# A change to a kernel

A Trainium2 kernel in raw Bass. Each change is traced through the code before it is run; then its result is given, and at the end why.

## The inputs

From the reference program:

~~~python
D_MODEL = 2048
BATCH = 1
SEQ = 256
DEPTH = 1
CTX_LEN = 256
GRID_W = 64
ATTN_HEADS = 8
ATTN_HEAD_DIM = 64
ATTN_VALUE_DIM = 2 * ATTN_HEAD_DIM
ATTN_WIDTH = ATTN_HEADS * ATTN_VALUE_DIM
QK_WIDTH = 2 * ATTN_HEADS * ATTN_HEAD_DIM
ROPE_THETA = 10000.0
Q_BLOCK = 128
POOL_WINDOWS = (2, 4, 8, 16)
POOL_GROUPS = len(POOL_WINDOWS)
POOL_WIDTH = D_MODEL // 2
POOL_GROUP_DIM = POOL_WIDTH // POOL_GROUPS
N_BRANCHES = 2
D_FF = 4 * D_MODEL
EPS = 1e-6
Q_OFF = 0
K_OFF = Q_OFF + QK_WIDTH
V_OFF = K_OFF + QK_WIDTH
P_OFF = V_OFF + ATTN_WIDTH
G_OFF = P_OFF + POOL_WIDTH
IN_WIDTH = G_OFF + N_BRANCHES * D_MODEL
DEPTH_2 = 2
N_MIXERS = 3
HEAD_DIM = 64
ROPE_DIM = HEAD_DIM // 4
ROPE_THETA_2 = 500000.0
NORM_EPS = 1e-5
A_HEADS = D_MODEL // HEAD_DIM
A_KV_HEADS = A_HEADS // 8
A_GROUP = A_HEADS // A_KV_HEADS
A_WIDTH = A_HEADS * HEAD_DIM
A_KV_WIDTH = A_KV_HEADS * HEAD_DIM
A_IN = 2 * A_WIDTH + 2 * A_KV_WIDTH
A_WINDOW = 128
A_QBLOCK = 128
B_HEADS = D_MODEL // HEAD_DIM
def setup_inputs(seed=0):
    out = dict(first_inputs(seed))
    for name, value in second_inputs(seed + 1).items():
        if name != "x":
            out[name + "_2"] = value
    return out
def setup_inputs(seed=0):
    import zlib
    import numpy as np
    out = dict(_drawn_inputs(seed))
    spreads = {}
    factors = {'q_norm_w': 4.414,
     'k_norm_w': 3.638,
     'lambda_q1': 8.0,
     'lambda_q2': 3.935,
     'norm_w_2': 8.0,
     'final_norm_w_2': 2.784,
     'a_sinks_2': 8.0,
     'b_cmp_k_pos_2': 8.0,
     'b_cmp_k_w1_2': 3.632,
     'b_cmp_k_w2_2': 3.637,
     'b_cmp_v_pos_2': 6.603}
    for name, (base, spread) in spreads.items():
        noise = np.random.default_rng([zlib.crc32(name.encode()), seed]).standard_normal(out[name].shape)
        drawn = base * np.exp(spread * noise) if base else spread * noise
        out[name] = __import__('jax').numpy.asarray(drawn.astype(out[name].dtype))
    for name, factor in factors.items():
        out[name] = (out[name] * factor).astype(out[name].dtype)
    return out
~~~

## The kernel

This version passes the check below. Parts that the changes do not touch are left out, as marked.

~~~python
from contextlib import ExitStack
import concourse.bass as bass
import concourse.mybir as mybir
import numpy as np
F32, F32R, I32 = mybir.dt.float32, mybir.dt.float32r, mybir.dt.int32
ACT = mybir.ActivationFunctionType
ALU = mybir.AluOpType
AX = mybir.AxisListType
P = 128
D = 2048
KT = D // P
NW = 512
UK = 4
L = 256
T = L // P
HEADS1, VD = 8, 128
W1 = 1024
# ... lines 18 to 20 left out
KVG = 4
# ... lines 22 to 35 left out
FRONT_COLS = {"q": 0, "k": W1, "v": 2 * W1, "u": 3 * W1}
# ... lines 37 to 40 left out
BY_BLOCK = [(b, rows) for b, (name, _) in enumerate(FRONT) for rows in range(2 if name in "kv" else 1)]
# ... lines 42 to 83 left out
STEPS = {0: ("turn", "b_kc"), 2: ("hidden", 0), 4: ("turn_hidden", 0), 5: ("out", 0), 6: ("turn", "b_vc"),
         7: ("turn", "b_q0"), 8: ("hidden", 1), 9: ("turn", "b_q1"), 10: ("turn_hidden", 1), 11: ("out", 1),
         12: ("turn", "b_ks"), 13: ("norm", 1), 14: ("turn", "b_kw"), 15: ("turn", "b_q2")}
def plus(base, step, i):
    return base if i is None else base + step * i
def dit_kernel(nc, a, out):
    ctx = ExitStack()
    sb = lambda n, s, d=F32: ctx.enter_context(nc.sbuf_tensor(n, s, d))
    sem = lambda n: ctx.enter_context(nc.semaphore(n))
# ... lines 93 to 96 left out
    xhi = sb("xhi", [P, KT, L], F32R)
    xlo = sb("xlo", [P, KT, L], F32R)
    with nc.sbuf_tensor("hhi", [P, 8, L], F32R) as hhi, nc.sbuf_tensor("hlo", [P, 8, L], F32R) as hlo:
        pass
    qkv = sb("qkv", [P, 10240])
    with nc.sbuf_tensor("front", [P, 8192], F32), nc.sbuf_tensor("ghi", [P, KT, L], F32R) as ghi, \
            nc.sbuf_tensor("glo", [P, KT, L], F32R) as glo:
        pass
    with nc.sbuf_tensor("front2", [P, 12288], F32), nc.sbuf_tensor("chi", [P, 4, L], F32R) as chi, \
            nc.sbuf_tensor("clo", [P, 4, L], F32R) as clo:
        pass
    arena = sb("arena", [P, 16384])
    res, rows, big = arena[:, 0:4096], arena[:, 4096:8192], arena[:, 8192:16384]
    res3, rows3 = v3(res, D), v3(rows, D)
    ident = sb("ident", [P, P])
    cols1 = sb("cols1", [P, P])
    cols2 = sb("cols2", [P, V_END])
    modcol = sb("modcol", [P, 64])
    scale_x, shift_x = sb("scale_x", [P, KT]), sb("shift_x", [P, KT])
    sel = sb("sel", [P, P + 2])
    tab = sb("tab", [P, 768])
    sinks = sb("sinks", [P, 32])
    silu_c = sb("silu_c", [P, 2, KT])
# ... lines 120 to 125 left out
    modrow1 = big[:, 0:512]
# ... lines 127 to 138 left out
    qk6 = v3(qkv[:, 0:6144], W1)
    v1 = v3(qkv[:, 6144:10240], W1)
    u_rows = v3(big[:, 6144:8192], W1)
    front_out = {("q", 0): qk6[:, 0:2], ("k", 0): qk6[:, 2:4], ("k", 1): qk6[:, 4:6], ("v", 0): v1[:, 0:2], ("v", 1): v1[:, 2:4],
                 ("u", 0): u_rows}
    gates = v3(big, 2 * D)
    dT = v3(res[:, 2048:4096], L)
# ... lines 146 to 148 left out
    poolw = big[:, 6144:8192].rearrange("p (g c n) -> p g c n", g=4, c=2)
    cosw, sinw = v3(tab[:, 0:384], HD), v3(tab[:, 384:768], HD)
    heads = v3(res[:, 0:2048], L)
    prob = v3(rows[:, 0:1024], NW)
    probT = rows[:, 1792:2304]
    slab2 = v3(rows[:, 3072:3840], P)
    slab = v3(rows[:, 1024:1792], P)
    slabT = rows[:, 2304:3072]
    orow, osq = v3(rows[:, 3840:4096], VD), sb("osq", [P, VD])[:, :]
    upa, upb = v3(res[:, 0:1024], NW), v3(res[:, 1024:2048], NW)
    yacc = v3(big[:, 0:4096], D)
    gated_out = v3(qkv[:, 0:1024], NW)
    cond_sum, ones = qkv[:, 4096:6144], sel[:, 0:P]
    mix_tile = lambda kt: 2 * (kt // 4) + kt % 2 + 8 * (kt % 4 // 2)
    ga_b, gm_b = qkv[:, 4096:6144], qkv[:, 6144:8192]
    gate_sum = (qkv[:, 8192:8704], qkv[:, 8832:9344])
    hid = v3(rows[:, 0:2048], W1)
    q2, z2 = v3(big[:, 0:4096], D), v3(big[:, 4096:8192], D)
# ... lines 167 to 208 left out
    fin_w, fin_junk = qkv[:, 3072:5120], v3(qkv[:, 5120:9216], D)
    acc = ctx.enter_context(nc.psum_tensor("acc", [P, 4, NW], F32))
    turn = ctx.enter_context(nc.psum_tensor("turn", [P, 2, NW], F32))
    aux = ctx.enter_context(nc.psum_tensor("aux", [P, 2, NW], F32))
    aux_flat = aux[:, :, :].rearrange("p b n -> p (b n)")
    turn_flat = turn[:, :, :].rearrange("p b n -> p (b n)")
    raw_in = [sem(f"raw_in{i}") for i in range(4)]
    hi_ready, lo_ready = sem("hi_ready"), sem("lo_ready")
    units_used, cond_used, shared_done = sem("units_used"), sem("cond_used"), sem("shared_done")
    acc_freed = sem("acc_freed")
    turned = sem("turned")
    hi_rounded, xt_ready = sem("hi_rounded"), sem("xt_ready")
    act_chain, dve_chain = sem("act_chain"), sem("dve_chain")
    params_in, setup_turned, cols_ready = sem("params_in"), sem("setup_turned"), sem("cols_ready")
    silu_exp, modw_ready = sem("silu_exp"), sem("modw_ready")
    sumsq_ready, mean_ready, rstd_ready = sem("sumsq_ready"), sem("mean_ready"), sem("rstd_ready")
    normed = sem("normed")
    modcol_ready, modcol_taken = sem("modcol_ready"), sem("modcol_taken")
    modrow_ready, bias_in, c_in, rows_in = sem("modrow_ready"), sem("bias_in"), sem("c_in"), sem("rows_in")
    ctx_in, first_params_in, b_mod_in = sem("ctx_in"), sem("first_params_in"), sem("b_mod_in")
    cond_ready, lam_done, sin_arg, sin_done = sem("cond_ready"), sem("lam_done"), sem("sin_arg"), sem("sin_done")
    lam_sum, half_set = sem("lam_sum"), sem("half_set")
    pool_in, pooled, pooled_copied = sem("pool_in"), sem("pooled"), sem("pooled_copied")
    slab_ready, slab_turned, slabT_ready = sem("slab_ready"), sem("slab_turned"), sem("slabT_ready")
    scores1, max1, exp1, attn1 = sem("scores1"), sem("max1"), sem("exp1"), sem("attn1")
    attn_turned, attnT_ready, head_out, head_done = sem("attn_turned"), sem("attnT_ready"), sem("head_out"), sem("head_done")
    head_sq = sem("head_sq")
    cond_summed, norm_columns, norm_taken = sem("cond_summed"), sem("norm_columns"), sem("norm_taken")
    y_done, y_ready, head_turned, headT_ready, up_hi, up_ready = (sem(n) for n in (
        "y_done", "y_ready", "head_turned", "headT_ready", "up_hi", "up_ready"))
    first_rows_done, first_rows_added = sem("first_rows_done"), sem("first_rows_added")
    x_in = [sem(f"x_in{n}") for n in range(4)]
    squared, res_done, norm_ready = (sem(n) for n in ("squared", "res_done", "norm_ready"))
    ctx_cond_ready, x_scaled = sem("ctx_cond_ready"), sem("x_scaled")
    zeroed, q_roped, sinks_set = sem("zeroed"), sem("q_roped"), sem("sinks_set")
    gT_ready, gates_turned = sem("gT_ready"), sem("gates_turned")
    weighted, final_act, final_dve = sem("weighted"), sem("final_act"), sem("final_dve")
    masks_in, roped, dup_ready, norm_set = (sem(n) for n in ("masks_in", "roped", "dup_ready", "norm_set"))
    flat_turned, flat_copied, norm_turned, norm_copied = (sem(n) for n in (
        "flat_turned", "flat_copied", "norm_turned", "norm_copied"))
    scored, topped, sink_set, exped, weighed, summed, round_summed, taken, gate_tanh, o_ready, o_hi = (sem(n) for n in (
        "scored", "topped", "sink_set", "exped", "weighed", "summed", "round_summed", "taken", "gate_tanh", "o_ready", "o_hi"))
    probs_turned = sem("probs_turned0"), sem("probs_turned1")
    probsT_ready = sem("probsT_act"), sem("probsT_dve")
    cmp_scored, cmp_topped, cmp_exped, cmp_weighed, cmp_pT_ready, v_wide_ready = (sem(n) for n in (
        "cmp_scored", "cmp_topped", "cmp_exped", "cmp_weighed", "cmp_pT_ready", "v_wide_ready"))
    cmp_w_in, blk_ready, hid_ready = (sem(n) for n in ("cmp_w_in", "blk_ready", "hid_ready"))
    gelu_x, gelu_arg, gelu_tanh, gelu_done, hT_turned, hT_ready, cmp_out, cmp_stored = (sem(n) for n in (
        "gelu_x", "gelu_arg", "gelu_tanh", "gelu_done", "hT_turned", "hT_ready", "cmp_out", "cmp_stored"))
    gated, fin_in, out_sent = sem("gated"), sem("fin_in"), sem("out_sent")
# ... lines 259 to 270 left out
    def chained(eng, signal):
        count = [0, 0]
        def link(ins, i=None):
            count[0] += 1
            ins.then_inc(signal, 1)
            eng.wait_ge(signal, plus(count[0], count[1], i))
        def looped(per, turns):
            count[1] = per
            start = count[0]
            def end():
                assert count[0] - start == per, (count[0] - start, per)
                count[0], count[1] = start + per * turns, 0
# ... lines 283 to 286 left out
    def _(sp):
        count = {"load": 0, "plain": 0, "mod": 0, "sum": 0}
        def load(kind, src, narrow=False):
            n = count["load"]
            assert LOADS[n] == kind
            count["load"], count[kind] = n + 1, count[kind] + 1
            if n >= 4:
                before = LOADS[0:n - 3]
                if before[-1] == "plain":
                    sp.wait_ge(lo_ready, 2 * before.count("plain"))
                elif before[-1] == "mod":
                    sp.wait_ge(cond_used, before.count("mod"))
                else:
                    sp.wait_ge(cond_summed, before.count("sum"))
            to = raw[:, n % 4].rearrange("p k (c n) -> p (k c) n", n=P) if narrow else raw[:, n % 4]
            sp.dma_start(to, src.rearrange("(k p) n -> p k n", p=P)).then_inc(raw_in[n % 4], 16)
        def load_condition():
            k, b = count["mod"] % 4, count["mod"] // 4
            c0 = (0 if b % 2 else D) + b // 2 * NW
            load("mod", a["w_mod"][k * 512:(k + 1) * 512, c0:c0 + NW])
        def load_summed():
            k, b = count["sum"] % 4, count["sum"] // 4
            c0 = 3 * D + b * NW if b < 8 else (2 * D, 5 * D)[(b - 8) // 4] + b % 4 * NW
            load("sum", a["w_mod"][k * 512:(k + 1) * 512, c0:c0 + NW])
        def load_unit(src, narrow=False):
# ... lines 312 to 325 left out
        for c in range(CONDITIONS_FIRST):
            load_condition()
            if c == 3:
                sp.dma_start(res3, a["x"].rearrange("(t p) n -> p t n", p=P)).then_inc(rows_in, 16)
# ... lines 330 to 368 left out
    def _(pool):
# ... lines 370 to 385 left out
        for dst, src in first:
            pool.dma_start(dst, src).then_inc(first_params_in, 16)
# ... lines 388 to 398 left out
        for dst, src in small:
            slow = {"allow_slow_non_contiguous": True} if dst.dtype == I32 else {}
            pool.dma_start(dst, src, **slow).then_inc(params_in, 16)
# ... lines 402 to 413 left out
        pool.dma_start(ga_b, a["b_mod"][2 * D:3 * D].partition_broadcast(P)).then_inc(bias_in, 16)
        pool.wait_ge(acc_freed, GROUP["wo"])
        for n in range(4):
# ... lines 417 to 419 left out
            pool.dma_start(res3[:, :, cols], a["x"].rearrange("(t p) n -> p t n", p=P)[:, :, cols]).then_inc(x_in[n], 16)
# ... lines 421 to 424 left out
        pool.dma_start(gm_b, a["b_mod"][5 * D:6 * D].partition_broadcast(P)).then_inc(bias_in, 16)
        pool.dma_start(tab[:, 0:672], a["c_masks"]).then_inc(masks_in, 16)
        root(RMS["a"], 2)
        at = ATTN["a"]
# ... lines 429 to 455 left out
    def _(act):
# ... lines 457 to 474 left out
        def banks(g):
            return acc[:, 2 * (g % 2):2 * (g % 2) + 2, :]
        def build(g, k, dst, scale=None, shift=None, i=None, per=0):
            bank = turn[:, g % 2, :]
            act.wait_ge(turned, plus(g + 1, per, i))
            out2 = dst[:, k:k + 2, :].rearrange("p k n -> p (k n)")
            if scale is None:
                act.activation(out2, bank, ACT.Copy).then_inc(hi_rounded, 1)
            elif shift is None:
                for n in range(2):
                    ins = act.activation(dst[:, k + n, :], bank[:, n * L:(n + 1) * L], ACT.Copy, scale=scale(k + n))
                ins.then_inc(hi_rounded, 1)
            else:
                if g % 8 >= 2:
                    act.wait_ge(xt_ready, g - 1)
                for n in range(2):
                    ins = act.activation(mtmp[:, g % 2, n * L:(n + 1) * L], bank[:, n * L:(n + 1) * L],
# ... lines 492 to 494 left out
        act.dma_start(c_rows[0:16], a["c"].rearrange("(r n) -> r n", n=P)).then_inc(c_in, 16)
        act.dma_start(c_rows[16:32], a["c_ctx"].rearrange("(r n) -> r n", n=P)).then_inc(c_in, 16)
        act.dma_start(ident[:, :], a["c_ident"]).then_inc(c_in, 16)
# ... lines 498 to 500 left out
        act.wait_ge(setup_turned, 1)
        act.activation(cols1[:, 96:128], aux[:, 0, 0:32], ACT.Copy).then_inc(cols_ready, 1)
        act.wait_ge(cols_ready, 1)
        act.activation(silu_c[:, :, :].rearrange("p c k -> p (c k)"), cols1[:, 96:128], ACT.Silu).then_inc(silu_exp, 1)
        def first_squares(i):
            if i > 0:
                act.wait_ge(sumsq_ready, i)
            act.activation(junk, arena[:, i * D:(i + 1) * D], ACT.Square, accum_out=lam[:, 4 + i:5 + i]).then_inc(sumsq_ready, 1)
        act.wait_ge(rows_in, 16)
        for i in range(T):
            first_squares(i)
        def copy_front_condition(m):
            act.wait_ge(cond_used, 4 * m + 4)
            act.wait_ge(modcol_ready, 1 + m)
            act.activation(modrow1, aux[:, 0, :], ACT.Copy).then_inc(modrow_ready, 1)
        def front_build(n):
            quarter, rows, pair = n // 4, n // 2 % 2, n % 2
            scale, shift = ((scale_x, shift_x), (scale_ctx, shift_ctx))[rows]
            dst = (xhi[:, 4 * quarter + 2 * pair:4 * quarter + 2 * pair + 2, :], chi[:, 2 * pair:2 * pair + 2, :])[rows]
            act.wait_ge(turned, n + 1)
# ... lines 521 to 525 left out
            for c in range(2):
                kt = 4 * quarter + 2 * pair + c
                ins = act.activation(mtmp[:, n % 2, c * L:(c + 1) * L], turn[:, n % 2, c * L:(c + 1) * L], ACT.Identity,
# ... lines 529 to 534 left out
        def take_product(p):
            front_done(act, p)
            act.activation(front_destination(p), banks(p), ACT.Copy).then_inc(acc_freed, 1)
        copy_front_condition(0)
        act.wait_ge(setup_turned, 2)
        act.activation(cols1[:, 0:96], turn[:, 0, 0:96], ACT.Copy)
        act.activation(big[:, 2304:2688], turn[:, 1, 0:384], ACT.Copy)
        act.activation(sinks[:, :], turn[:, 1, 384:416], ACT.Copy)
        act.activation(cols2[:, :], turn[:, 0, P:P + V_END], ACT.Copy).then_inc(cols_ready, 1)
        copy_front_condition(1)
        split_halves(0, 1)
        round_scaled(0)
        round_scaled(1)
        split_halves(1, 3)
        for quarter in range(4):
            for b in range(8):
                u = 8 * quarter + b
                products = [12 * quarter + p for p, (c, _) in enumerate(FRONT_PRODUCTS[quarter]) if c == b]
# ... lines 553 to 567 left out
                if (quarter, b) == (0, 1):
                    act.wait_ge(ctx_in, 16)
                    for i in range(T, 2 * T):
                        first_squares(i)
# ... lines 572 to 582 left out
                if quarter == 3 and b in (3, 4):
                    for n in range(2 * (b - 3), 2 * (b - 3) + 2):
                        act.wait_ge(pooled, n + 1)
                        act.activation(dT[:, 2 * n:2 * n + 2, :].rearrange("p k n -> p (k n)"), turn[:, n % 2, :], ACT.Copy)\
                           .then_inc(pooled_copied, 1)
        u0, g0 = UNIT["att"], GROUP["att"]
        def copy_pool(g):
            act.wait_ge(y_done, g + 1)
            for d in range(2):
                ins = act.activation(dT[:, 2 * g + d, :], acc[:, 3, d * L:(d + 1) * L], ACT.Copy,
                                     scale=cols2[:, V_POOL + 2 * g + d:V_POOL + 2 * g + d + 1])
            ins.then_inc(y_ready, 1)
        def copy_head(h):
            act.wait_ge(head_turned, h + 1)
            act.activation(heads[:, h, :], aux[:, 1, 256:512], ACT.Copy, scale=cols2[:, V_SUBLN:V_SUBLN + 1]).then_inc(headT_ready, 1)
        def round_up(g):
            src = dT[:, 2 * g:2 * g + 2, :] if g < 4 else heads[:, 2 * g - 8:2 * g - 6, :]
# ... lines 600 to 604 left out
            act.activation(xhi[:, 2 * g:2 * g + 2, :], src, ACT.Copy).then_inc(up_hi, 1)
        for h in range(HEADS1):
            act.wait_ge(slab_turned, 1 + (h + 1))
            act.activation(slabT, aux_flat[:, 0:768], ACT.Copy).then_inc(slabT_ready, 1)
            def exponentials(t):
                act.wait_ge(max1, plus(t + 1, T, h))
                for c in range(2):
                    ins = act.activation(prob[:, c, :], turn[:, c, :], ACT.Exp, scale=HD ** -0.5,
                                         bias=lam[:, c:c + 1], accum_out=lam[:, 2 + c:3 + c])
                ins.then_inc(exp1, 1)
            def copy_probs(t):
                act.wait_ge(attn_turned, plus(t + 1, T, h))
                act.activation(probT, aux[:, 0, :], ACT.Copy).then_inc(attnT_ready, 1)
            def copy_output(t):
                act.wait_ge(head_out, plus(t + 1, T, h))
                act.activation(orow[:, t, :], acc[:, 2, 0:VD], ACT.Copy).then_inc(head_sq, 1)
# ... lines 621 to 693 left out
        def quarter(e, u0, b0, loads=16):
            def relu(n):
                group_done(u0 + 4 * n + 3, e, 16)
                act.activation(hid[:, :, n * NW:(n + 1) * NW], banks(n), ACT.Relu).then_inc(acc_freed, 1)
# ... lines 698 to 717 left out
        def mean_squares():
            for t in range(T):
                act.activation(rows3[:, t], res3[:, t], ACT.Square, accum_out=lam[:, 6 + t:7 + t]).then_inc(sumsq_ready, 1)
# ... lines 721 to 734 left out
        def copy_norm(n, at):
            act.wait_ge(norm_turned, n + 1)
            act.activation(at["norm"], aux[:, 1, 0:L], ACT.Copy).then_inc(norm_copied, 1)
# ... lines 738 to 758 left out
        def attention(name):
# ... lines 760 to 777 left out
            def copy_probs(q):
# ... lines 779 to 782 left out
                act.activation(at["probT"][q % 2][:, 0:2 * keys], turn[:, 0, 0:2 * keys], ACT.Copy).then_inc(probsT_ready[0], 1)
# ... lines 784 to 818 left out
        for n in range(4):
# ... lines 820 to 832 left out
            else:
                act.activation(gT, banks(g0 + 3)[:, 0, 0:L], ACT.Copy).then_inc(gT_ready, 1)
        def step(kind, n):
# ... lines 836 to 839 left out
            elif kind == "hidden":
                act.wait_ge(hid_ready, n + 1)
                act.activation(hx, aux[HD:HD + 60, 0, 0:256], ACT.Copy).then_inc(gelu_x, 1)
                act.wait_ge(gelu_arg, n + 1)
                act.activation(hy, hy, ACT.Tanh, scale=0.7978845608028654).then_inc(gelu_tanh, 1)
            elif kind == "turn_hidden":
                act.wait_ge(hT_turned, n + 1)
                if n == 0:
                    act.activation(hT, v3(aux[:, 1, 0:120], 60), ACT.Copy).then_inc(hT_ready, 1)
                else:
                    for k in range(2):
                        src = aux[:, 1, k * 60:(k + 1) * 60].rearrange("p (g n) -> p g n", g=KVG)
                        ins = act.activation(hT_wide[:, k, :].rearrange("p (g h n) -> p g h n", g=KVG, h=HG),
                                             src.unsqueeze(2).to_broadcast([P, KVG, HG, NC]), ACT.Copy)
                    ins.then_inc(hT_ready, 1)
            elif kind == "out":
                act.wait_ge(cmp_out, n + 1)
                if n == 0:
                    for c in range(2):
                        on = slice(c * HD, (c + 1) * HD)
                        ins = act.activation(kc_pair[on, :, c, :], aux[on, 0, 0:60].rearrange("p (g n) -> p g n", g=KVG), ACT.Copy)
                    ins.then_inc(cmp_stored, 1)
                else:
                    act.activation(v_all, aux[0:HG * NC, 0, 0:256], ACT.Copy).then_inc(cmp_stored, 1)
        for u in range(16):
            split(u0 + 13 + u + 2, 1)
            if u == 0:
                act.wait_ge(gates_turned, 1)
                scaled(gate_b, v3(banks(g0 + 3)[:, 1, 0:L], P)[:, :, 0:B_GATES], ACT.Sigmoid, norm).then_inc(acc_freed, 1)
# ... lines 869 to 878 left out
        for t in range(T):
# ... lines 880 to 882 left out
            for half in range(t, 2):
                part = rows3[:, t, half * W1:(half + 1) * W1]
                act.activation(part, part, ACT.Copy, scale=rstd[:, t:t + 1]).then_inc(final_act, 1)
    @block.vector
    def _(dve):
        dve.sem_inc(modcol_taken, 1)
# ... lines 889 to 901 left out
        def banks(g):
            return acc[:, 2 * (g % 2):2 * (g % 2) + 2, :]
        def build(g, k, hi, lo, scale=None, shift=False, i=None, per=0):
            dve.wait_ge(hi_rounded, plus(g + 1, per, i))
            bank = turn[:, g % 2, :]
# ... lines 907 to 909 left out
            elif scale is None:
                dve.tensor_tensor(flat(lo), bank, flat(hi).bitcast(F32), ALU.subtract).then_inc(xt_ready, 1)
            else:
                for n in range(2):
                    ins = dve.scalar_tensor_tensor(lo[:, k + n, :], bank[:, n * L:(n + 1) * L], scale(k + n),
                                                   hi[:, k + n, :].bitcast(F32), ALU.mult, ALU.subtract)
                ins.then_inc(xt_ready, 1)
        def left_operand_of_conditions():
            sc = silu_c[:, :, :].rearrange("p c k -> p k c")
            dve.memset(cflat[:, 2 * KT:], 0.0).then_inc(modw_ready, 1)
            dve.tensor_copy(cvec, sc).then_inc(modw_ready, 1)
        def mean_of_blocks(t, sums, eps):
            dve.wait_ge(sumsq_ready, sums)
            link(dve.tensor_reduce(mean[:, t:t + 1], sq_part[:, t:t + 1], AX.X, ALU.add))
            dve.tensor_scalar(mean[:, t:t + 1], mean[:, t:t + 1], 1.0 / D, eps, ALU.mult, ALU.add).then_inc(mean_ready, 1)
        dve.wait_ge(silu_exp, 1)
        left_operand_of_conditions()
        def first_mean(t0):
            dve.wait_ge(sumsq_ready, t0 + T)
            dve.tensor_scalar(mean[:, t0:t0 + T], lam[:, 4 + t0:4 + t0 + T], 1.0 / D, EPS1, ALU.mult, ALU.add).then_inc(mean_ready, 1)
        def first_norm(t0):
            dve.wait_ge(rstd_ready, t0 // T + 1)
            for i in range(t0, t0 + T):
                part = arena[:, i * D:(i + 1) * D]
                dve.tensor_scalar(part, part, rstd[:, i:i + 1], None, ALU.mult).then_inc(normed, 1)
        first_mean(0)
        first_norm(0)
        mc = modcol[:, :].rearrange("p (s c) -> p c s", c=2)
# ... lines 938 to 943 left out
        def scale_rows(n):
            dve.wait_ge(turned, n + 1)
            for k in range(2 * n, 2 * n + 2):
                ins = dve.tensor_scalar(mtmp[:, n, (k % 2) * L:(k % 2 + 1) * L], turn[:, n, (k % 2) * L:(k % 2 + 1) * L],
                                        scale_x[:, k:k + 1], shift_x[:, k:k + 1], ALU.mult, ALU.add)
            ins.then_inc(x_scaled, 1)
        def take_front_condition(m):
            quarter, shift = divmod(m, 2)
            at = (0 if shift else 32) + 8 * quarter
            dve.wait_ge(modcol_ready, 1 + m + 1)
            dve.tensor_copy(modcol[:, at:at + 8], aux[:, 1, 0:8]).then_inc(modcol_taken, 1)
            if shift:
                dve.wait_ge(modcol_taken, 1 + m + 1)
                dve.wait_ge(cols_ready, 2)
                scales(4 * quarter, 0)
                if quarter:
                    scales(4 * quarter, 1)
        def front_build(n):
            to = 2 * (n % 2) + (0 if n // 2 % 2 else 4 * (n // 4))
            hi, lo = (chi, clo) if n // 2 % 2 else (xhi, xlo)
# ... lines 964 to 1000 left out
        def mean_squares(h, i):
            src = qk6[:, :, bass.ds(h * P, P)]
            link(dve.tensor_tensor(slab, src, src, ALU.mult), i)
            link(dve.tensor_reduce(mean[:, 0:12], slab.rearrange("p s (c d) -> p (s c) d", c=2), AX.X, ALU.add), i)
            dve.tensor_scalar(mean[:, 0:12], mean[:, 0:12], 1.0 / HD, EPS1, ALU.mult, ALU.add).then_inc(mean_ready, 1)
        def rotate(h, i, root):
            src = qk6[:, :, bass.ds(h * P, P)]
            dve.wait_ge(rstd_ready, root)
            link(dve.tensor_tensor(pairs_of(slab), pairs_of(src),
# ... lines 1010 to 1036 left out
        def sum_for_norm(count):
            for c in range(norm_summed, norm_summed + count):
# ... lines 1039 to 1052 left out
        for quarter in range(4):
            for b in range(8):
# ... lines 1055 to 1069 left out
                if (quarter, b) == (3, 7):
# ... lines 1071 to 1074 left out
                    dve.tensor_copy(modcol[:, :], aux[:, 1, 448:512]).then_inc(norm_taken, 1)
# ... lines 1076 to 1095 left out
        def low_up(g):
            dve.wait_ge(up_hi, g + 1)
            src = dT[:, 2 * g:2 * g + 2, :] if g < 4 else heads[:, 2 * g - 8:2 * g - 6, :]
            dve.tensor_tensor(xlo[:, 2 * g:2 * g + 2, :], src, xhi[:, 2 * g:2 * g + 2, :].bitcast(F32), ALU.subtract).then_inc(up_ready, 1)
# ... lines 1100 to 1160 left out
        def add_condition(b):
# ... lines 1162 to 1165 left out
            dve.tensor_tensor(part, aux[:, 1 if b < 4 else b % 2, :], part, ALU.add).then_inc(modcol_taken, 1)
# ... lines 1167 to 1192 left out
        for n in range(4):
# ... lines 1194 to 1210 left out
            dve.wait_ge(modcol_taken, 1 + CONDITIONS1 + n + 1)
            cols = slice(n * NW, (n + 1) * NW)
            if n < 3:
# ... lines 1214 to 1216 left out
                dve.tensor_tensor(res3[:, :, cols], res3[:, :, cols], gated_out, ALU.add).then_inc(acc_freed, 1)
# ... lines 1218 to 1223 left out
        def norm_rows(t, n):
            part = slice(n * NW, (n + 1) * NW)
            dve.wait_ge(rstd_ready, RMS["mlp"] + t + 1)
            dve.tensor_scalar(rows3[:, t, part], res3[:, t, part], rstd[:, t:t + 1], None, ALU.mult).then_inc(normed, 1)
# ... lines 1228 to 1259 left out
        def quarter(e, u0, g0, b0, s0, last=False, conditions=False):
# ... lines 1261 to 1289 left out
            for n in range(4):
# ... lines 1291 to 1304 left out
                if last:
                    dve.wait_ge(modcol_taken, 1 + CONDITIONS1 + 8)
                    dve.wait_ge(acc_freed, g0 + 2 + n + 1)
                    link(dve.tensor_tensor(part, part, bc(gm_b[:, cols].unsqueeze(1), [P, T, NW]), ALU.mult))
                    dve.tensor_tensor(res3[:, :, cols], res3[:, :, cols], part, ALU.add).then_inc(res_done, 1)
            if not last:
                split(u0 + 18, 1, e, 16)
        def norms(n, root):
            dve.wait_ge(sumsq_ready, 4 + 4 * T + T * n)
            dve.tensor_scalar(mean[:, 0:T], lam[:, 6:8], 1.0 / D, EPS2, ALU.mult, ALU.add).then_inc(mean_ready, 1)
# ... lines 1315 to 1343 left out
        def twice(src):
            src = src.rearrange("p t (g d) -> p t g d", g=KVG)
            dve.tensor_copy(kdup[:, :, :, 0:HD], src)
            dve.tensor_copy(kdup[:, :, :, HD:P], src).then_inc(dup_ready, 1)
# ... lines 1348 to 1363 left out
        def attention(name):
# ... lines 1365 to 1369 left out
            def half_gate(g):
                group_done(UNIT[at["z"]] + 4 * g + 3)
                dve.wait_ge(norm_copied, z0 // KVG + 1)
                dve.tensor_tensor(v3(at["half"][g], L), acc[:, 2:4, :].rearrange("p b (c n) -> p (b c) n", c=2),
                                  bc(at["norm"].unsqueeze(1), [P, 4, L]), ALU.mult).then_inc(acc_freed, 1)
# ... lines 1375 to 1406 left out
            def copy_probs(q):
# ... lines 1408 to 1411 left out
                dve.tensor_copy(at["probT"][q % 2][:, 512:512 + 2 * keys], turn[:, 1, 0:2 * keys]).then_inc(probsT_ready[1], 1)
            def outputs(n):
# ... lines 1414 to 1419 left out
                dve.tensor_tensor(v3(at["o"][n], P), v3(aux[:, n % 2, :], P), gate3[:, :, t * P:(t + 1) * P], ALU.mult)                   .then_inc(taken, 1)
# ... lines 1421 to 1426 left out
            def compressed_maxima(n):
# ... lines 1428 to 1430 left out
                if n >= 1:
                    dve.tensor_copy(cmp_pT, aux[0:HG * NC, n % 2, P:2 * P]).then_inc(cmp_pT_ready, 1)
# ... lines 1433 to 1447 left out
            for q in range(ns + 4):
# ... lines 1449 to 1462 left out
                elif name == "b" and q == ns:
                    dve.wait_ge(cmp_scored, ROUNDS + 1)
                    dve.tensor_copy(cmp_pT, aux[0:HG * NC, 0, P:2 * P]).then_inc(cmp_pT_ready, 1)
# ... lines 1466 to 1543 left out
        for i in range(3, 16):
            split(UNIT["b_out"] + i + 2, 1)
            if i in OUT_DONE and i < 15:
# ... lines 1547 to 1551 left out
                dve.tensor_tensor(rows3[:, :, cols], res3[:, :, cols], bc(fin_w[:, cols].unsqueeze(1), [P, T, NW]), ALU.mult)
        cols = slice(3 * NW, 4 * NW)
        for t in range(T):
# ... lines 1555 to 1562 left out
            dve.tensor_tensor(rows3[:, t, cols], res3[:, t, cols], fin_w[:, cols], ALU.mult).then_inc(weighted, 1)
# ... lines 1564 to 1566 left out
        dve.tensor_scalar(rows3[:, 1, 0:W1], rows3[:, 1, 0:W1], rstd[:, 1:2], None, ALU.mult).then_inc(final_dve, 1)
    @block.tensor
    def _(pe):
        for signal, n in ((modcol_ready, 1), (slab_turned, 1)):
            pe.sem_inc(signal, n)
        def multiply(u, k, k_units, bank0, k_first=0, hi=xhi, lo=xlo, i=None, per=0, tiles=range(UK), used=True, tile=lambda kt: kt,
                     rows=range(T), rounded=None):
            for half in range(2):
# ... lines 1575 to 1579 left out
                if rounded is not None:
                    pe.wait_ge(hi_rounded, rounded)
                for x, w in ((hi, whi), (lo, whi), (hi, wlo)):
                    if w is wlo and pair[0] % 2 == 0:
                        pe.wait_ge(lo_ready, plus(2 * u + 1 + half, 2 * per, i))
                    if x is lo and rounded is not None:
                        pe.wait_ge(xt_ready, rounded)
                        rounded = None
                    for kk in pair:
                        kt = k_first + UK * k + kk
                        for t in rows:
                            mm = pe.matmul(acc[:, bank0 + t, :], x[:, tile(kt), t * P:(t + 1) * P], w[:, u % 2, kk],
                                           start=kt == k_first and x is hi and w is whi,
                                           stop=kt == k_first + UK * k_units - 1 and w is wlo, skip_group_check=True)
# ... lines 1594 to 1596 left out
        def last_units(u, bank0, hi, lo, tile=lambda kt: kt, between=None):
            for t in range(T):
                for k, tiles in ((2, (0, 1, 2, 3)), (3, (0, 1)), (3, (2, 3))):
                    if between is not None and (t, k, tiles[0]) == (T - 1, 3, 2):
# ... lines 1601 to 1604 left out
        def product(u0, g, k_units, k_first=0, hi=xhi, lo=xlo, built=None, i=None, per=0, g_count=0, g_per=0):
            if g_count >= 2:
                pe.wait_ge(acc_freed, plus(g_count - 1, g_per, i))
            for k in range(k_units):
                multiply(u0 + k, k, k_units, 2 * (g % 2), k_first, hi, lo, i, per, rounded=None if built is None else built(k))
# ... lines 1610 to 1616 left out
            mm.then_inc(cond_used, 1)
        def front_condition(c):
            if c % 4 == 0:
                pe.wait_ge(modrow_ready, c // 4)
            condition(c, c % 4, aux[:, 0, :])
        def front_columns(m):
            pe.wait_ge(modrow_ready, m + 1)
            pe.wait_ge(modcol_taken, 1 + m)
            for s in range(4):
                mm = pe.matmul(aux[:, 1, 2 * s:2 * s + 2], modrow1[:, s * P:(s + 1) * P], sel[:, P:P + 2], start=True, stop=True)
            mm.then_inc(modcol_ready, 1)
        def norm_column(g, columns):
            pe.wait_ge(cond_summed, 4 * g + 4)
            pe.wait_ge(modcol_taken, 1 + columns)
            for s in range(4):
                at = 448 + 8 * g + 2 * s
                mm = pe.matmul(aux[:, 1, at:at + 2], norm_sums[g][:, s * P:(s + 1) * P], sel[:, 0:2], start=True, stop=True)
            mm.then_inc(norm_columns, 1)
        def front_rows(n):
            quarter, src, pair = n // 4, (res3, rows3)[n // 2 % 2], n % 2
            if n >= 2:
                pe.wait_ge(xt_ready, n - 1)
            for k in range(2):
                for t in range(T):
                    kt = 4 * quarter + 2 * pair + k
                    mm = pe.transpose(turn[:, n % 2, k * L + t * P:k * L + (t + 1) * P], src[:, t, kt * P:(kt + 1) * P], ident[:, :])
            mm.then_inc(turned, 1)
        def turn_rows(name, src, pairs=range(8), i=None, per=0, ready=None):
            for g in pairs:
                n = (BUILD[name] if name in BUILD else name) + g
                if ready is not None:
                    ready(g)
                if n >= 2:
                    pe.wait_ge(xt_ready, plus(n - 1, per, i))
                for k in range(2):
                    for t in range(T):
                        mm = pe.transpose(turn[:, n % 2, k * L + t * P:k * L + (t + 1) * P],
                                          src[:, t, (2 * g + k) * P:(2 * g + k + 1) * P], ident[:, :])
                mm.then_inc(turned, 1)
        def built(name, i=None, per=0):
            return lambda k: plus(BUILD[name] + 2 * k + 2, per, i)
        def first_group(name, build, src, hi=xhi, lo=xlo, ready=None):
            g = GROUP[name]
            turn_rows(build, src, range(4), ready=ready)
            pe.wait_ge(acc_freed, g - 1)
            for k in range(4):
                pe.wait_ge(xt_ready, built(build)(k))
                for kk in range(UK):
                    multiply(UNIT[name] + k, k, 4, 2 * (g % 2), 0, hi, lo, tiles=(kk,))
                    if k == 0:
                        turn_rows(build, src, (4 + kk,), ready=ready)
        def turned_groups(name, count, build, src):
            first_group(name, build, src)
            product(UNIT[name] + 4, GROUP[name] + 1, 4, built=built(build), g_count=GROUP[name] + 1)
            groups(name, count // 2 - 1, first=2, build=build)
# ... lines 1672 to 1676 left out
        pe.wait_ge(c_in, 48)
        pe.transpose(aux[:, 0, 0:32], c_rows, ident[0:32, 0:32]).then_inc(setup_turned, 1)
        pe.wait_ge(modw_ready, 2)
        for c in range(4):
            front_condition(c)
        pe.wait_ge(first_params_in, 16 * SMALL_FIRST)
        pe.wait_ge(b_mod_in, 16)
        pe.transpose(turn[:, 0, 0:96], vec1[0:96, :], ident[0:96, 0:96])
        pe.transpose(turn[:, 0, P:P + V_END], vec2[0:V_END, :], ident[0:V_END, 0:V_END])
        pe.matmul(turn[:, 1, 0:416], sel[0:1, 0:P], param_row, start=True, stop=True).then_inc(setup_turned, 1)
        front_columns(0)
        for c in range(4):
            front_condition(4 + c)
        pe.wait_ge(normed, T)
        pe.wait_ge(cols_ready, 2)
        front_rows(0)
        front_rows(1)
        front_columns(1)
        next_condition, columns = 8, 2
        for p, (quarter, (b, rows)) in enumerate((q, x) for q in range(4) for x in FRONT_PRODUCTS[q]):
            shared, u = FRONT[b][0] in "kv", 8 * quarter + b
            if p >= 2:
                pe.wait_ge(acc_freed, p - 1)
            for part in range(2):
                hi, lo, k_first = (chi, clo, 0) if rows else (xhi, xlo, 4 * quarter)
                mm = multiply(u, 0, 1, 2 * (p % 2), k_first, hi, lo, tiles=(2 * part, 2 * part + 1), used=rows == shared,
                              rounded=4 * quarter + 2 * rows + part + 1)
# ... lines 1704 to 1710 left out
            if quarter == rows == 0:
                for _ in range(EARLY_CONDITIONS.get(b, 0)):
                    front_condition(next_condition)
# ... lines 1714 to 1716 left out
            if quarter < 3:
# ... lines 1718 to 1721 left out
                if rows == shared:
# ... lines 1723 to 1725 left out
                    for _ in range(FRONT_CONDITIONS[quarter][b] if (quarter, b) != (0, 1) else 0):
                        front_condition(next_condition)
                        next_condition += 1
            elif rows == shared and b in (3, 4):
                pe.wait_ge(pool_in, 16)
                pe.wait_ge(acc_freed, 12 * quarter + 2)
                for n in range(2 * (b - 3), 2 * (b - 3) + 2):
# ... lines 1733 to 1736 left out
                    for c in range(2):
                        s = 2 * n + c
                        for t in range(T):
                            mm = pe.matmul(turn[:, n % 2, c * L:(c + 1) * L], u_rows[:, t, s * P:(s + 1) * P], band[:, t, s // 2, :],
# ... lines 1741 to 1744 left out
        def turn_head(h):
# ... lines 1746 to 1748 left out
            for t in range(T):
                mm = pe.transpose(aux[:, 1, 256 + t * P:256 + (t + 1) * P], orow[:, t, :], ident[:, :])
            mm.then_inc(head_turned, 1)
        def pool_product(g):
# ... lines 1753 to 1757 left out
            for d in range(2):
                for c in range(2):
                    mm = pe.matmul(acc[:, 3, d * L:(d + 1) * L], poolw[:, g, c, d * P:(d + 1) * P], dT[:, 2 * g + c, :],
                                   start=c == 0, stop=c == 1)
            mm.then_inc(y_done, 1)
        for h in range(HEADS1):
# ... lines 1764 to 1767 left out
            def scores(t):
                pe.wait_ge(exp1, 1 + (plus(t, T, h)))
                for c in range(2):
                    on = slice(c * HD, (c + 1) * HD)
                    mm = pe.matmul(turn[:, c, :], slabT[on, t * P:(t + 1) * P], slabT[on, 256:768], start=True, stop=True)
                mm.then_inc(scores1, 1)
            def turn_probs(t):
                pe.wait_ge(attn1, plus(t + 1, T, h))
                for k in range(4):
                    mm = pe.transpose(aux[:, 0, k * P:(k + 1) * P], prob[:, 0, k * P:(k + 1) * P], ident[:, :])
# ... lines 1778 to 1810 left out
        def sum_rows(b):
            pe.wait_ge(cond_summed, SUM["gates"] + (4 * b + 4 if b < 4 else 32))
            pe.wait_ge(modcol_taken, 1 + CONDITIONS1 + (b if b < 4 else b - 1))
            total, bank = (gate_sum[b % 2], 1) if b < 4 else (cond_sum[:, (b - 4) * NW:(b - 3) * NW], b % 2)
            pe.matmul(aux[:, bank, :], ones, total, start=True, stop=True).then_inc(modcol_ready, 1)
# ... lines 1816 to 1872 left out
        def quarter(e, u0, g0, b0, s0, first=False, last=False):
# ... lines 1874 to 1894 left out
            for n in range(1, 4):
                pe.wait_ge(acc_freed, plus(g0 + 1 + n, 6, e))
                for k in range(2):
                    for tiles in ((0, 1), (2, 3)):
                        multiply(u0 + 8 + 2 * n + k, k, 2, 2 * (n % 2), 0, hhi, hlo, e, 16, tiles=tiles)
                        if last and k == 1 and tiles[0] == 0:
                            turn_rows("a", res3, (2 * n - 2, 2 * n - 1), ready=lambda g: pe.wait_ge(res_done, g // 2 + 1))
# ... lines 1902 to 1922 left out
        for g in range(5):
            pe.wait_ge(acc_freed, g0 + g - 1)
            for k in range(4):
                multiply(u0 + 4 * g + k, k, 4, 2 * (g % 2), rounded=built("a")(k) if g == 0 else None)
                if g == 0 and k == 1:
                    turn_rows("a", res3, (6, 7), ready=lambda g: pe.wait_ge(res_done, 4))
# ... lines 1929 to 2151 left out
def shape_constants():
    f = np.float32
    sel = np.zeros((P, P + 2), f)
# ... lines 2155 to 2215 left out
~~~

## The check

Each version is built for the chip and then run in the instruction-level simulator with its race detector on. The run must end, and the outputs must be finite and agree with the reference within bounds. A version can fail by a data race, a semaphore race, a deadlock, NaN or inf, wrong values, a read of memory that it has not written, or a refusal by the build. The simulator fills memory that was never written with NaN and refuses most reads of bytes that still belong to an earlier tile.

## Change 1, to the kernel above

~~~diff
--- before.py
+++ after.py
@@ -105,9 +105,13 @@
     with nc.sbuf_tensor("front2", [P, 12288], F32), nc.sbuf_tensor("chi", [P, 4, L], F32R) as chi, \
             nc.sbuf_tensor("clo", [P, 4, L], F32R) as clo:
         pass
+    with nc.sbuf_tensor("arena_r", [P, 16384], F32R) as arena_r:
+        pass
     arena = sb("arena", [P, 16384])
     res, rows, big = arena[:, 0:4096], arena[:, 4096:8192], arena[:, 8192:16384]
     res3, rows3 = v3(res, D), v3(rows, D)
+    with nc.sbuf_tensor("ident_r", [P, P], F32R) as ident_r:
+        pass
     ident = sb("ident", [P, P])
     cols1 = sb("cols1", [P, P])
     cols2 = sb("cols2", [P, V_END])
@@ -1650,8 +1654,9 @@
                     pe.wait_ge(xt_ready, plus(n - 1, per, i))
                 for k in range(2):
                     for t in range(T):
-                        mm = pe.transpose(turn[:, n % 2, k * L + t * P:k * L + (t + 1) * P],
-                                          src[:, t, (2 * g + k) * P:(2 * g + k + 1) * P], ident[:, :])
+                        at = (0 if src is res3 else 4096) + t * (W1 if src is hid else D) + (2 * g + k) * P
+                        mm = pe.transpose(turn[:, n % 2, k * L + t * P:k * L + (t + 1) * P].bitcast(F32R),
+                                          arena_r[:, at:at + P], ident_r[:, :])
                 mm.then_inc(turned, 1)
         def built(name, i=None, per=0):
             return lambda k: plus(BUILD[name] + 2 * k + 2, per, i)
~~~

### Trace

1. The diff, hunk by hunk:
 - `arena_r`, [P, 16384] F32R, is opened and closed directly before `arena = sb("arena", [P, 16384])`.
 - `ident_r`, [P, P] F32R, is opened and closed directly before `ident = sb("ident", [P, P])`.
 - `turn_rows`: the output slice of `turn` is bitcast to F32R. The data comes from `arena_r[:, at:at + P]` with a computed `at`, and the identity from `ident_r`. Waits and increments stay unchanged.

2. Do the aliases cover the same bytes? `arena_r` needs 16384 * 4 = 65536 bytes per partition and closes with `pass`. `arena` then opens with the same shape and element size. No persistent allocation lies between the close and the open. `ident_r` and `ident` are 512 bytes each, also back to back. The file obtains `hhi`/`hlo` over `qkv` by the same nesting, so the address reasoning is that of a stack allocator. `res3`, `rows3` and `hid` are views and take no space. Peak space does not grow.

3. Does `at` name the right column for each printed source?
 - `res3 = v3(res, D)` starts at 0. Take t = 0, g = 0, k = 0: `at` = 0. A middle trip, t = 1, g = 3, k = 1: 2048 + 7*128 = 2944. The last, t = 1, g = 7, k = 1: 2048 + 15*128 = 3968, ending at 4096, the end of `res`.
 - `rows3 = v3(rows, D)` starts at 4096. Its last trip is 4096 + 3968 = 8064, ending at 8192, the end of `rows`.
 - `hid = v3(rows[:, 0:2048], W1)` starts at 4096 with stride 1024. With four pairs, its last trip is 4096 + 1024 + 7*128 = 6016, ending at 6144, the end of `hid`.
 The printed calls `turn_rows("a", res3, ...)` pass that very object, so `src is res3` holds. `src is hid` is likewise an identity test on one outer name. The calls for some other groups are left out; a source outside these three views would be misaddressed, but none is printed.

4. Who writes the bytes read under the new names? No line writes `arena_r` or `ident_r` as such. `ident` is loaded by `act.dma_start(ident[:, :], a["c_ident"])`, and PE waits `pe.wait_ge(c_in, 48)` before any transpose. For `res3` in the last expert, `.then_inc(res_done, 1)` follows the final add and the call waits `res_done` at `g // 2 + 1`. Pair g = 0 needs columns 0:256, inside the first 512, so value 1 is enough. Pairs 6 and 7 wait for 4. The bytes are physically filled and ordered by unchanged semaphores. A check by bytes is therefore satisfied.

5. Does overwriting gain a hazard? The read ranges equal the old ones, so the later writers guarded by `turned` keep their ordering: `mm.then_inc(turned, 1)` still sits on the last of four transposes. TensorE matmuls complete in program order per the Trainium skill (tensor engine page), so shorter transposes do not break the single increment. PSUM bank `n % 2` is still protected by `xt_ready` at n - 1.

6. Are the operands legal? Data, identity and output are all F32R. The data is 128 by 128, the output 128 four-byte columns of one 2 KiB bank. The PSUM page states that transposes write the input dtype uncast, so a four-byte transpose matches the F32R output. The two-slot packing warning concerns 1- and 2-byte elements. The kernel already feeds F32R operands to `pe.matmul`. A builder rule that F32R operands come from a rounding writer is conceivable: `arena` is written as F32. The Trainium skill does not say whether that applies to transposes or follows aliases. This stays open as a risk.

7. Would values lose bits? The consumers split `turn` into `hi` and `lo`: `dve.tensor_tensor(flat(lo), bank, flat(hi).bitcast(F32), ALU.subtract)`. If the transpose rounded to F32R, `lo` would be nearly zero and precision would fall. "Uncast" describes a move of the input elements, which supports preservation, though it does not state directly that F32R reading keeps all 32 bits. Readers use `turn` as F32 on the same bytes, so the bitcast changes no layout.

8. Do neighbouring instructions conflict? `front_rows`, `turn_head` and `turn_probs` keep F32 `ident`; PE reads both names only after `c_in`. The changed transposes between accumulating matmuls write `turn`, not `acc`, so clearing bits in a `turn` bank touches no open group of `acc`.

9. Weighing: addresses, offsets, waits and bank use close. The riskiest access is `arena_r[:, at:at + P]`, closed for bytes by the adjacent `arena = sb("arena", [P, 16384])` and for timing by the unchanged `res_done` waits. Remaining risks are a build refusal over unrounded F32R data, then rounding, then an unseen source. The forecast is a pass.

Verdict before the run: it passes the check (chance of passing: 69 in 100).

### Result

The version read memory that it had not written, or went out of bounds.

~~~text
RuntimeError: Attempt to read data for sbuf tensor ident_r (id: 22) accessed memory that's potentially conflicting with
  - ident (line 91, 
~~~

## Why change 1 failed

Another version passed the same check. Against the failing version (the hunks that bear on the fault; 8 others are left out):

~~~diff
--- before.py
+++ after.py
@@ -105,13 +105,9 @@
     with nc.sbuf_tensor("front2", [P, 12288], F32), nc.sbuf_tensor("chi", [P, 4, L], F32R) as chi, \
             nc.sbuf_tensor("clo", [P, 4, L], F32R) as clo:
         pass
-    with nc.sbuf_tensor("arena_r", [P, 16384], F32R) as arena_r:
-        pass
     arena = sb("arena", [P, 16384])
     res, rows, big = arena[:, 0:4096], arena[:, 4096:8192], arena[:, 8192:16384]
     res3, rows3 = v3(res, D), v3(rows, D)
-    with nc.sbuf_tensor("ident_r", [P, P], F32R) as ident_r:
-        pass
     ident = sb("ident", [P, P])
     cols1 = sb("cols1", [P, P])
     cols2 = sb("cols2", [P, V_END])
@@ -1654,9 +1655,8 @@
                     pe.wait_ge(xt_ready, plus(n - 1, per, i))
                 for k in range(2):
                     for t in range(T):
-                        at = (0 if src is res3 else 4096) + t * (W1 if src is hid else D) + (2 * g + k) * P
-                        mm = pe.transpose(turn[:, n % 2, k * L + t * P:k * L + (t + 1) * P].bitcast(F32R),
-                                          arena_r[:, at:at + P], ident_r[:, :])
+                        mm = pe.transpose(turn[:, n % 2, k * L + t * P:k * L + (t + 1) * P],
+                                          src[:, t, (2 * g + k) * P:(2 * g + k + 1) * P], ident[:, :])
                 mm.then_inc(turned, 1)
         def built(name, i=None, per=0):
             return lambda k: plus(BUILD[name] + 2 * k + 2, per, i)
~~~

The change closes `ident_r` with `pass`, then `ident = sb("ident", [P, P])` takes the next allocation of the same size, so it very likely lands on the same 512 bytes per partition. The only printed writer is `act.dma_start(ident[:, :], a["c_ident"])`, under the name `ident`; nothing writes `ident_r`. The changed `pe.transpose(..., arena_r[:, at:at + P], ident_r[:, :])` then reads bytes the simulator has recorded for `ident`. The message says this: the read of `ident_r` is "potentially conflicting with" `ident`.

The deciding rule comes from the check's text and the message: most reads under a name whose bytes belong to another tensor are refused, whatever value lies there, and this read of `ident_r` was. `arena_r` has the same pattern against `arena`, though the message does not name it.

The two printed hunks remove both aliases and read `src` and `ident[:, :]` again. That cures the read by restoring the owning names.

The reported fault harms only in the checker. At equal addresses the chip would read the identity that `pe.wait_ge(c_in, 48)` already guards. Whether an F32R transpose keeps all bits of `src` is not run, and the Trainium skill says only that transposes write the input dtype uncast.

The trace in hindsight. Step 4 failed. It stated "no line writes `arena_r` or `ident_r` as such" and then "A check by bytes is therefore satisfied", assuming the checker follows physical bytes only. The check's own statement, that most reads of bytes still belonging to an earlier tile are refused, together with the order close `ident_r`, open `ident`, load `ident`, read `ident_r`, pointed to the refusal. Step 9 repeated the assumption as "closed for bytes".

Step 2 used `hhi`/`hlo` as a model for address placement, which holds, but did not ask whether a read through one name of data written through another had any precedent in the printed code. The printed precedent for a change of type is a view of the same tensor, `.bitcast(F32)`.

Step 5 spoke of "shorter transposes", which nothing printed supports. Step 7 leaned on "uncast" for bit preservation, which it admitted is not stated. The column arithmetic of step 3 recounts correctly.

To carry over. When a change reads a closed `sbuf_tensor` alias laid under a later tensor, check that the bytes were written under the alias's own name: for most reads, equal addresses and a correct semaphore do not satisfy this simulator.
